# A change to a kernel

A Trainium2 kernel in raw Bass. Each change is traced through the code before it is run; then its result is given, and at the end why.

## The inputs

From the reference program:

~~~python
D_MODEL = 1024
BATCH = 1
SEQ = 512
DEPTH = 1
CHUNK = 64
SGU_BLOCK = 128
D_A = 1024
A_GROUPS = 8
A_GROUP_DIM = D_A // A_GROUPS
D_B = 1024
POOL_WINDOWS = (2, 4, 8, 16)
B_GROUPS = len(POOL_WINDOWS)
B_GROUP_DIM = D_B // B_GROUPS
D_C = 1024
CONV_WIDTH = 3
N_BRANCH = 3
SPLIT_SIZES = (D_A, D_A, D_A, D_B, D_B, D_C, D_C, D_C, D_C, N_BRANCH * D_MODEL)
N_IN = sum(SPLIT_SIZES)
SPLIT_OFFSETS = tuple(int(o) for o in np.cumsum(SPLIT_SIZES)[:-1])
RMS_EPS = 1e-6
LN_EPS = 1e-5
DEPTH_2 = 2
N_EVEN = (DEPTH_2 + 1) // 2
N_ODD = DEPTH_2 // 2
EPS = 1e-6
W_A = 1024
S5_GROUP = 16
S5_GROUPS = W_A // S5_GROUP
S5_STATE = 64
S5_DT_MIN = 1e-3
S5_DT_MAX = 1e-1
W_B = 1024
CONV_K = 31
EV_INNER = W_A + W_B
EV_IN = 2 * W_A + 3 * W_B
GLA_HEADS = 4
GLA_DV = 2048
GLA_DK = GLA_DV // 2
GLA_HK = GLA_DK // GLA_HEADS
GLA_HV = GLA_DV // GLA_HEADS
GLA_LOWRANK = 16
GLA_TAU = 16.0
GLA_CHUNK = 64
OD_IN = 2 * GLA_DK + 2 * GLA_DV + GLA_LOWRANK
_drawn_inputs = setup_inputs
def setup_inputs(seed=0):
    out = dict(first_inputs(seed))
    for name, value in second_inputs(seed + 1).items():
        if name != "x":
            out[name + "_2"] = value
    return out
def setup_inputs(seed=0):
    import zlib
    import numpy as np
    out = dict(_drawn_inputs(seed))
    spreads = {}
    factors = {'sgu_ln_g': 4.017,
     'sgu_ln_b': 8.0,
     'sgu_b': 3.22,
     'pool_b': 8.0,
     'conv_b': 8.0,
     's5_lambda_re_2': 200.0,
     's5_b_glu_2': 8.0,
     'conv_ln_b_2': 3.204,
     's5_lambda_im_2': 28.376,
     's5_log_dt_2': 30.528,
     's5_b_re_2': 38.88,
     's5_b_im_2': 39.656,
     's5_c_re_2': 39.024,
     's5_c_im_2': 38.84}
    for name, (base, spread) in spreads.items():
        noise = np.random.default_rng([zlib.crc32(name.encode()), seed]).standard_normal(out[name].shape)
        drawn = base * np.exp(spread * noise) if base else spread * noise
        out[name] = __import__('jax').numpy.asarray(drawn.astype(out[name].dtype))
    for name, factor in factors.items():
        out[name] = (out[name] * factor).astype(out[name].dtype)
    return out
~~~

## The kernel

This version passes the check below. Parts that the changes do not touch are left out, as marked.

~~~python
from contextlib import ExitStack
import numpy as np
import concourse.bass as bass
from concourse import mybir
F32 = mybir.dt.float32
F32R = mybir.dt.float32r
U32 = mybir.dt.uint32
ALU = mybir.AluOpType
ACT = mybir.ActivationFunctionType
P = 128
SEQ = 512
D = 1024
KT = D // P
TT = SEQ // P
NC = 512
RING = 4
SGU_GROUPS = 8
CHUNK = 64
POOL_WINDOWS = (2, 4, 8, 16)
PPAD = 16
CONV_K = 31
CPAD = CONV_K - 1
RMS_EPS = 1e-6
LN_EPS = 1e-5
S5_GROUP = 16
S5_STATE = 64
SEG, SEG_CH = 8, 16
T4 = 4
NCH = SEQ // T4
FB = 8
PAIRS = D // (2 * S5_GROUP)
PP = PAIRS - 8
HEADS = 4
HK = 256
HV = 512
LOWRANK = 16
GLA_TAU = 16.0
GCH = SEQ // CHUNK
TWO_PI = 2.0 * np.pi
PI_A = 6.28125
PI_B = float(np.float32(np.floor((TWO_PI - PI_A) * 2 ** 21) / 2 ** 21))
PI_C = float(np.float32(TWO_PI - PI_A - PI_B))
ROUND = 12582912.0
VEC = {n: i for i, n in enumerate(
    ["norm_g", "pool_b", "pool_scale", "conv_w0", "conv_w1", "conv_w2", "conv_b", "norm_pre0", "norm_pre1",
     "b_glu", "conv_b_2", "ln_g2", "ln_b2", "b_pw", "gla_norm_g"])}
VEC_CONV = 16
N_VEC = VEC_CONV + CONV_K
JOBS = []
def _add(name, chunks=0, side=0, a=0, d=0, lo=None):
    JOBS.append((name, chunks, side, a, d, lo))
def _section(name, a=0, d=0, chunks=4):
    for u in range(2):
        _add(f"{name}.{u}", chunks, 0, a, d)
# ... lines 55 to 110 left out
NAMES = [j[0] for j in JOBS]
def _sum(column, upto):
    return sum(j[column] for j in JOBS[:upto])
def chunks_before(name):
    return _sum(1, NAMES.index(name))
def used_after(name):
    return _sum(1, NAMES.index(name) + 1)
def side_after(name, k=0):
    i = NAMES.index(name)
    return _sum(2, i) + (k if k else JOBS[i][2])
def act_after(name, k=0):
    i = NAMES.index(name)
    return _sum(3, i) + (k if k else JOBS[i][3])
def dve_after(name, k=0):
    i = NAMES.index(name)
    return _sum(4, i) + (k if k else JOBS[i][4])
UNITS = [j[0] for j in JOBS if j[1]]
N_STATIC = _sum(1, len(JOBS))
HEAD_CHUNKS = 16
V_AT, R_AT, QK_AT = 0, 4, 8
HST = 5
HSEQ_ACT, HSEQ_DVE = 6, 12
def out_at(last):
    return QK_AT if last else QK_AT + 4
def head_base(h):
    return h * HEAD_CHUNKS + (N_STATIC + 4)
def loaded(h, at, last=False):
    before = 16 * (N_STATIC // RING) + 32
    return h * 80 + before + {V_AT: 16, R_AT: 32, QK_AT: 48 if last else 64, QK_AT + 4: 80}[at]
W_IN = {n: i * D for i, n in enumerate(
    ["a_u", "a_v", "a_z", "b_p", "b_z", "c_h", "c_b", "c_c", "c_z", "g0", "g1", "g2"])}
EV_IN = {n: i * D for i, n in enumerate(["a_in", "a_z2", "b_val", "b_gate", "b_z2"])}
class Order:
    def __init__(self, eng, sem):
        self.eng, self.sem, self.n, self.base = eng, sem, 0, 0
    def inc(self, instruction):
        instruction.then_inc(self.sem, 1)
        self.n += 1
        return self.n
    def wait(self, n=None):
        self.eng.wait_ge(self.sem, self.base + (self.n if n is None else n))
def three_branch_s5_gla_kernel(nc, a, out):
    ctx = ExitStack()
    with ctx:
        def sem(name):
            return ctx.enter_context(nc.semaphore(name))
        at = {}
        start = nc.sbuf_base + -nc.sbuf_base % 32
        def region(name, size):
            at[name] = region.top
            region.top += size
# ... lines 162 to 167 left out
        ctx.enter_context(nc.sbuf_tensor("arena", [P, (region.top - nc.sbuf_base + 3) // 4], F32))
        def put(name, where, shape, dt=F32, skip=0):
            return nc.alloc_sbuf_tensor_at(name, [P, *shape], dt, offset=at[where] + skip, align_bytes=4)
        WR = put("WR", "WR", [RING, 2, NC])
        WH = put("WH", "WH", [RING, 2, NC], F32R)
        WL = put("WL", "WL", [RING, 2, NC], F32R)
        HH = put("HH", "HH", [KT, SEQ], F32R)
        HL = put("HL", "HL", [KT, SEQ], F32R)
        YH = put("YH", "YH", [KT, SEQ], F32R)
        YL = put("YL", "YL", [KT, SEQ], F32R)
        ident = put("ident", "ident", [P])
        PRM = put("PRM", "PRM", [8 * N_VEC])
        TMP = put("TMP", "TMP", [2, NC])
        XN0 = put("XN0", "R1", [TT, D])
        V = put("V", "R1", [TT, D])
        CH = put("CH", "R1", [KT, PPAD + SEQ])
        U = put("U", "R2", [KT, SEQ])
        X = put("X", "R3", [TT, D])
        WIN = put("WIN", "R3", [3, PPAD + SEQ])
        M = put("M", "R4", [KT, SEQ])
        XN1 = put("XN1", "R4", [TT, D])
        G = put("G", "R5", [KT, SEQ])
        LNROWS = put("LNROWS", "R5", [2, D])
        SGW = put("SGW", "R5", [SGU_GROUPS, P], skip=8192)
        SGWT = put("SGWT", "R6", [SGU_GROUPS, P])
        SGB = put("SGB", "R6", [SGU_GROUPS, P], skip=4096)
        PW = put("PW", "R6", [4, 2, 256])
        FROW = put("FROW", "R6", [D])
        PR = put("PR", "R6", [3, P])
        GRE = put("GRE", "YH", [PAIRS, 5, S5_GROUP])
        GNI = put("GNI", "YH", [PAIRS, 5, S5_GROUP], skip=10240)
        TM = put("TM", "YH", [PAIRS, 64], skip=20480)
        CRAW = put("CRAW", "YH", [2, 4, P], skip=28672)
        KS = put("KS", "YH", [PAIRS // 2, T4, S5_GROUP], skip=28672)
        WST = put("WST", "R4", [2, PAIRS, T4, S5_GROUP])
        BRAW = put("BRAW", "R5", [2, PAIRS, S5_GROUP], skip=12288)
        WTS = put("WTS", "R3", [2, PAIRS, 64])
        PT = put("PT", "R3", [2, PAIRS, S5_GROUP])
        DT2 = put("DT2", "R3", [PAIRS, 64], skip=4096)
        LS = put("LS", "R6", [20, PAIRS], skip=1536)
        LAM = put("LAM", "LAM", [3, PAIRS])
        DCOL = put("DCOL", "SMALL", [PAIRS])
        INVC = put("INVC", "SMALL", [PPAD], skip=128)
        MJ = put("MJ", "SMALL", [4], skip=192)
# ... lines 212 to 214 left out
        STAT = put("STAT", "SMALL", [4, 4], skip=272)
        BNA = put("BNA", "SMALL", [4, 2], skip=336)
        EPS = put("EPS", "SMALL", [2], skip=368)
        BNS = put("BNS", "R6", [TT, 2, 6])
        CP = put("CP", "R1", [KT, CPAD + SEQ])
        UT = put("UT", "R2", [PAIRS, NCH])
        YA = put("YA", "R2", [KT, SEQ])
        WT = [put("WT_re", "R3", [PAIRS, P]), put("WT_im", "R5", [PAIRS, P])]
        VT = [put("VT_0", "R3", [2, PAIRS // 2, P]), put("VT_1", "HL", [2, PAIRS // 2, P])]
        T6 = [put("T6_0", "R5", [PAIRS // 2, P], skip=8192), put("T6_1", "R6", [PAIRS // 2, P])]
        X1 = put("X1", "R3", [TT, D])
        AS = put("AS", "R4", [2, 32, T4, S5_GROUP])
        AZ = put("AZ", "R4", [KT, SEQ])
        BZ = put("BZ", "R5", [KT, SEQ])
        XN2 = put("XN2", "R5", [TT, D])
        MU = put("MU", "R6", [SEQ])
        RS = put("RS", "R6", [SEQ])
        ONES = put("ONES", "R6", [P], skip=2048)
        GLUV = put("GLUV", "R6", [2, NC], skip=4096)
        GATEV = put("GATEV", "R4", [2, NC])
        SQ = put("SQ", "R3", [KT, SEQ])
        TAB = put("TAB", "R6", [2, PAIRS, SEG_CH])
        LAM64 = put("LAM64", "R6", [3, PAIRS], skip=4096)
        Q0 = put("Q0", "R6", [2, PAIRS, SEG_CH // 2], skip=4608)
        SEG1 = put("SEG1", "R5", [2, PAIRS, SEG])
        SEG2 = put("SEG2", "R5", [2, PAIRS, SEG], skip=2048)
        SEGV = put("SEGV", "R5", [2, 2, PAIRS - PP, SEG], skip=4096)
        FIX = put("FIX", "R5", [2, FB, SEG - 1, SEG_CH - 1])
        PROW0 = put("PROW0", "YL", [D])
        S = put("S", "YH", [2, PAIRS, NCH])
        YT = put("YT", "HH", [T4, D])
        YO = put("YO", "R2", [TT, D])
        YO2 = put("YO2", "R2", [TT, D])
        QK = put("QK", "R1", [4, SEQ])
        BC = put("BC", "R1", [2, SEQ], skip=8192)
        ET = put("ET", "R1", [2, SEQ], skip=12288)
        LWR = put("LWR", "R4", [KT, LOWRANK], skip=8192)
        LWH = put("LWH", "R4", [KT, P], F32R)
        LWL = put("LWL", "R4", [KT, P], F32R, skip=4096)
        QD = put("QD", "R4", [2, SEQ])
        KE = put("KE", "R4", [2, SEQ], skip=4096)
        KD1 = put("KD1", "R4", [2, TT, CHUNK], skip=8192)
        KTK = put("KTK", "R4", [TT, 2, P], skip=12288)
        PROW1 = put("PROW1", "R4", [D])
        V2 = put("V2", "R5", [TT, HV])
        RR = put("RR", "R5", [4, SEQ], skip=8192)
        ATS = put("ATS", "R6", [TT, P])
        CMASK = put("CMASK", "R6", [P], skip=2048)
        SMASK = put("SMASK", "R6", [2 * SEQ], skip=2560)
        GU = put("GU", "R6", [HK], skip=6656)
        LR = put("LR", "TMP", [SEQ])
        DEC = put("DEC", "TMP", [2, GCH], skip=2048)
        DD = put("DD", "TMP", [2, TT], skip=2112)
        OH = put("OH", "YH", [4, SEQ], F32R)
        OL = put("OL", "YH", [4, SEQ], F32R, skip=8192)
        ST = put("ST", "YL", [2, 2, HV])
        ON = put("ON", "YL", [TT, HV], skip=8192)
        KX = put("KX", "YL", [2, SEQ], skip=8192)
        QX = put("QX", "YL", [2, SEQ], skip=12288)
        PS = ctx.enter_context(nc.psum_tensor("PS", [P, 8, NC], F32))
        def bank(name, m):
            return PS[:, 4 * (NAMES.index(name) % 2) + m, :]
        d_wt = nc.dram_tensor("d_wt", [P, 2, PAIRS, P], F32, kind="Internal").ap()
        d_g = nc.dram_tensor("d_g", [P, 2, PAIRS, P], F32, kind="Internal").ap()
        d_tm = nc.dram_tensor("d_tm", [P, PAIRS, P], F32, kind="Internal").ap()
        d_x1 = nc.dram_tensor("d_x1", [SEQ, D], F32, kind="Internal").ap()
# ... lines 281 to 299 left out
        pool_rep = sem("pool_rep")
        sgw_masked = sem("sgw_masked")
        tmp_free = sem("tmp_free")
        ya_ready, d_ready, yb_ready, pads = sem("ya_ready"), sem("d_ready"), sem("yb_ready"), sem("pads")
        cpads = sem("cpads")
        x1_done, xn1, sq1, std1, sq2, std2 = (sem(n) for n in (
            "x1_done", "xn1", "sq1", "std1", "sq2", "std2"))
        states, conv_done = sem("states"), sem("conv_done")
        dve_states = sem("dve_states")
        carried, states_fixed = sem("carried"), sem("states_fixed")
        ya_final, z_cent, z_sq, z_norm, z_act, ones_in = (sem(n) for n in (
            "ya_final", "z_cent", "z_sq", "z_norm", "z_act", "ones_in"))
        sq3, std3, x2_done, sq4, std4, xn2 = (sem(n) for n in ("sq3", "std3", "x2_done", "sq4", "std4", "xn2"))
        lw_in, lw_zero, lw_hi, lw_lo, gla_consts = (sem(n) for n in (
            "lw_in", "lw_zero", "lw_hi", "lw_lo", "gla_consts"))
        gu_in = sem("gu_in")
        e_abs, g_scan, e_q, e_ke, e_d, dec_in, qd_done, kx_done, qx_done = (sem(n) for n in (
            "e_abs", "g_scan", "e_q", "e_ke", "e_d", "dec_in", "qd_done", "kx_done", "qx_done"))
        lr_out, g_out, kt_out, sc_out, d_out, o_out, ot_out = (sem(n) for n in (
# ... lines 319 to 327 left out
        def col(name, kt, n=1):
            c = 8 * VEC[name] + kt
            return PRM[:, c:c + n]
        def tokens(dram):
            return dram.rearrange("(t p) d -> p t d", p=P)
        def correction(b, ri, q, slot):
            seg = S[:, :, FB * b:FB * b + FB, :].rearrange("p r g (s j) -> p r g s j", j=SEG_CH)
            shape = [P, FB, SEG - 1, SEG_CH - 1]
            return (FIX[:, slot], seg[:, ri, :, 1:SEG, 0:SEG_CH - 1],
                    TAB[:, q, FB * b:FB * b + FB, 0:SEG_CH - 1].unsqueeze(2).to_broadcast(shape),
                    seg[:, ri ^ q, :, 0:SEG - 1, SEG_CH - 1:SEG_CH].to_broadcast(shape),
                    ALU.subtract if (ri, q) == (0, 1) else ALU.add)
        x_d = tokens(a["x"][0])
        ctx.enter_context(nc.allow_non_contiguous_dma(reason="small S5 tables, loaded once"))
        block = ctx.enter_context(nc.Block())
        @block.sync
        def _(sp):
# ... lines 345 to 350 left out
            for name, n in rows:
                src = a[name][0] if name == "conv_w" else a[name]
                sp.dma_start(PR[r0:r0 + 8 * n, 0, :], src.rearrange("k (r p) -> (k r) p", p=P)).then_inc(prm_in, 16)
                r0 += 8 * n
# ... lines 355 to 358 left out
            def halves_out(dst, src, which):
                for g in range(2):
                    half = slice(64 * g, 64 * g + 64)
                    sp.dma_start(dst[half, :, half], src(half)).then_inc(which, 16)
            def chunk(n, src, first=False):
                slot = n % RING
                if n >= RING:
                    sp.wait_ge(w_lo, n - RING + 1)
                sp.dma_start(WR[:, slot, :, :], src.rearrange("(k p) n -> p k n", p=P)).then_inc(w_loaded[slot], 16)
            def c_tables():
                for i, name in enumerate(("s5_c_re_2", "s5_c_im_2")):
                    src = a[name][0].rearrange("(t r g) p n -> r g p t n", r=8, g=2)
                    for r in range(8):
                        for g in range(2):
                            sp.dma_start(CRAW[16 * r:16 * r + 16, i, :, 64 * g:64 * g + 64], src[r, g]).then_inc(c_in, 16)
            def unit(name, src, col0):
                for q in range(4):
                    chunk(chunks_before(name) + q, src[q * 2 * P:(q + 1) * 2 * P, col0:col0 + NC])
            def section(name, src, col0, rows=D):
                n0 = chunks_before(name + ".0")
                per = rows // (2 * P)
                if n0 < RING:
                    for u in range(2):
                        if u:
                            c_tables()
                        for q in range(per):
                            chunk(n0 + u * per + q, src[q * 2 * P:(q + 1) * 2 * P, col0 + u * NC:col0 + (u + 1) * NC])
                    return
                with sp.Fori(0, 2) as u:
                    for q in range(per):
                        slot = q % RING
                        sp.wait_ge(w_lo, u * per + (n0 + q - RING + 1))
                        sp.dma_start(WR[:, slot, :, :],
                                     src[q * 2 * P:(q + 1) * 2 * P, bass.ds(u * NC + col0, NC)]
                                     .rearrange("(k p) n -> p k n", p=P)).then_inc(w_loaded[slot], 16)
# ... lines 394 to 408 left out
            sp.wait_ge(banks_dve, dve_after("w_t.3"))
            for ri in range(2):
                halves_out(d_wt[:, ri], lambda h: WTS[h, ri, :, :], s5_out)
            section("b_p", w_in, W_IN["b_p"])
            sp.wait_ge(lagged, 2)
# ... lines 414 to 438 left out
            sp.wait_ge(m_acc, 16)
            for ri in range(2):
                sp.dma_start(WT[ri][:, :, :].rearrange("p r n -> p (r n)"), d_wt[:, ri].rearrange("p r n -> p (r n)")).then_inc(wt_in, 16)
            section("a_in", ev_in, EV_IN["a_in"])
            unit("b_val.1", ev_in, EV_IN["b_val"] + NC)
            unit("b_gate.1", ev_in, EV_IN["b_gate"] + NC)
            sp.wait_ge(side_done, side_after("s5_z.3"))
            def vt_in_half(i):
                sp.dma_start(VT[i][:, :, :, :].rearrange("p r g n -> p r (g n)"),
                             d_g[:, :, 16 * i:16 * i + 16, :].rearrange("p r g n -> p r (g n)")).then_inc(vt_in, 16)
            def t6_in_half(i):
                sp.dma_start(T6[i][:, :, :].rearrange("p g n -> p (g n)"),
                             d_tm[:, 16 * i:16 * i + 16, :].rearrange("p g n -> p (g n)")).then_inc(t6_in, 16)
            vt_in_half(0)
            t6_in_half(0)
            section("a_z2", ev_in, EV_IN["a_z2"])
            section("b_z2", ev_in, EV_IN["b_z2"])
            unit("glu.0", a["s5_w_glu_2"][0], 0)
            sp.wait_ge(states_fixed, 2)
            t6_in_half(1)
            sp.wait_ge(weights_used, used_after("b_z2.1"))
            vt_in_half(1)
            unit("glu.1", a["s5_w_glu_2"][0], NC)
            ev_out = a["ev_w_out_2"][0]
            section("ev_a", ev_out[0:D, :], 0)
            sp.wait_ge(sq_used, KT)
            sp.dma_start(X1[:, :, :], tokens(d_x1)).then_inc(x1_in, 16)
            sp.wait_ge(ya_final, 8)
# ... lines 467 to 472 left out
            def head_chunk(n, j, pieces):
                sp.wait_ge(w_lo, n + (j - RING + 1))
                for c0, width, src in pieces:
                    sp.dma_start(WR[:, j % RING, :, c0:c0 + width],
                                 src.rearrange("(k p) n -> p k n", p=P)).then_inc(w_loaded[j % RING], 16)
            def in_rows(q, col, width):
                return od_in[q * 2 * P:(q + 1) * 2 * P, bass.ds(col, width)]
            def qk_in(n, h):
                for q in range(4):
                    head_chunk(n, q, [(0, HK, in_rows(q, h * HK, HK)), (HK, HK, in_rows(q, h * HK + HEADS * HK, HK))])
            def gu_rows(h):
                sp.dma_start(GU[0:LOWRANK, :], a["gla_w_gate_up_2"][0][:, bass.ds(h * HK, HK)]).then_inc(gu_in, 16)
                sp.dma_start(GU[LOWRANK:LOWRANK + 1, :], a["gla_b_gate_2"][0:1, bass.ds(h * HK, HK)]).then_inc(gu_in, 16)
# ... lines 486 to 511 left out
        def _(pool):
            seq = Order(pool, pool_seq)
            pool.memset(TMP[:, :, :], 0.0).then_inc(zeroed, 1)
            for i, name in enumerate(("s5_b_re_2", "s5_b_im_2")):
                pool.dma_start(BRAW[:, i, :, :], a[name][0].rearrange("(r g) n q -> (g n) r q", g=2)).then_inc(b_in, 16)
            seq.inc(pool.memset(ident[:, :], 0.0))
# ... lines 518 to 532 left out
            def tt(o, x, y, op):
                seq.wait()
                return seq.inc(pool.tensor_tensor(o, x, y, op))
            def ts(o, x, s1, s2, op0, op1):
                seq.wait()
                return seq.inc(pool.tensor_scalar(o, x, s1, s2, op0, op1))
# ... lines 539 to 580 left out
            def wide(row):
                return row.unsqueeze(2).to_broadcast([P, PAIRS, S5_GROUP])
# ... lines 583 to 585 left out
            def cmul(ore, oim, xre, xim, yre, yim, signs=(ALU.subtract, ALU.add)):
                tt(P0, xre, yre, ALU.mult)
                tt(P1, xim, yim, ALU.mult)
                tt(ore, P0, P1, signs[0])
                tt(P0, xim, yre, ALU.mult)
                tt(P1, xre, yim, ALU.mult)
                tt(oim, P0, P1, signs[1])
# ... lines 593 to 617 left out
            def dcol():
                return DCOL[:, :].unsqueeze(2).to_broadcast([P, PAIRS, 64])
            def eye(half):
                return ident[:, 64 * half:64 * half + 64].unsqueeze(1).to_broadcast([P, PAIRS, 64])
# ... lines 622 to 628 left out
            for ri in range(2):
                pool.tensor_copy(WST[:, ri, :, 0:T4 - 1, :],
                                 WST[:, ri, :, T4 - 1:T4, :].to_broadcast([P, PAIRS, T4 - 1, S5_GROUP])).then_inc(pool_rep, 1)
            pool.wait_ge(side_done, side_after("sgu.1"))
            pool.memset(CH[:, :, 0:PPAD], 0.0).then_inc(pads, 1)
# ... lines 634 to 644 left out
            n = 1
            while n < SEG_CH:
                by = [TAB[:, i, :, n - 1:n].to_broadcast([P, PAIRS, n]) for i in range(2)]
                x = [TAB[:, i, :, 0:n] for i in range(2)]
                q0, q1 = Q0[:, 0, :, 0:n], Q0[:, 1, :, 0:n]
                for i, (y0, y1, op) in enumerate(((by[0], by[1], ALU.subtract), (by[1], by[0], ALU.add))):
                    tt(q0, x[0], y0, ALU.mult)
                    tt(q1, x[1], y1, ALU.mult)
                    tt(TAB[:, i, :, n:2 * n], q0, q1, op)
                n *= 2
            for i in range(2):
                ts(LAM64[:, i, :].unsqueeze(2), TAB[:, i, :, SEG_CH - 1:SEG_CH], 1.0, None, ALU.mult, ALU.bypass)
            ts(LAM64[:, 2, :].unsqueeze(2), TAB[:, 1, :, SEG_CH - 1:SEG_CH], -1.0, None, ALU.mult, ALU.bypass)
            seq.wait()
            pool.wait_ge(banks_act, act_after("s5_z.3"))
            SV = S[:, :, :, :].rearrange("p r g (s j) -> p r g s j", j=SEG_CH)
            per_step = 4
            first = seq.n
            def chunk_of(v, j):
                return v[:, :, :, :, bass.ds(j, 1)].rearrange("p r g s j -> p r g (s j)")
            with pool.Fori(0, SEG_CH - 1) as j:
                seq.base, seq.n = j * per_step, first
                now, nxt = chunk_of(SV[:, :, 0:PP], j), chunk_of(SV[:, :, 0:PP], j + 1)
                nre, nim = chunk_of(SV[:, 0:1, 0:PP], j + 1), chunk_of(SV[:, 1:2, 0:PP], j + 1)
                pool.wait_ge(states, j + 1)
                seq.inc(pool.tensor_tensor(SEG1[:, :, 0:PP, :], LAM[:, 0:1, 0:PP].unsqueeze(3).to_broadcast([P, 2, PP, SEG]), now, ALU.mult))
                seq.inc(pool.tensor_tensor(SEG2[:, :, 0:PP, :], LAM[:, 1:3, 0:PP].unsqueeze(3).to_broadcast([P, 2, PP, SEG]), now, ALU.mult))
                seq.wait()
                seq.inc(pool.tensor_tensor(nxt, nxt, SEG1[:, :, 0:PP, :], ALU.add))
# ... lines 674 to 676 left out
                assert seq.n - first == per_step
            seq.base, seq.n = 0, first + per_step * (SEG_CH - 1)
            pool.wait_ge(states, SEG_CH)
            pool.wait_ge(dve_states, 1)
            for g in range(1, SEG):
                now, nxt = [S[:, :, :, SEG_CH * k - 1:SEG_CH * k] for k in (g, g + 1)]
                tt(ST1[:, :, :].unsqueeze(3), LAM64[:, 0:1, :].to_broadcast([P, 2, PAIRS]).unsqueeze(3), now, ALU.mult)
                tt(ST2[:, :, :].unsqueeze(3), LAM64[:, 1:3, :].unsqueeze(3), now, ALU.mult)
                tt(nxt, nxt, ST1[:, :, :].unsqueeze(3), ALU.add)
                tt(nxt[:, 1:2], nxt[:, 1:2], ST2[:, 0:1, :].unsqueeze(3), ALU.add)
                seq.wait()
                o = pool.tensor_tensor(nxt[:, 0:1], nxt[:, 0:1], ST2[:, 1:2, :].unsqueeze(3), ALU.add)
                if g < SEG - 1:
                    seq.inc(o)
                else:
                    o.then_inc(carried, 1)
            pool.wait_ge(carried, 1)
            for b in range(PAIRS // FB - 1):
                for q in range(2):
                    fix, into, by, end, op = correction(b, 0, q, 0)
                    tt(fix, by, end, ALU.mult)
                    seq.wait()
                    o = pool.tensor_tensor(into, into, fix, op)
                    if q == 0 or b < PAIRS // FB - 2:
                        seq.inc(o)
                    else:
                        o.then_inc(states_fixed, 1)
            pool.wait_ge(sq_used, KT)
            pool.wait_ge(z_norm, KT)
            pool.wait_ge(tmp_free, 32)
            seq.inc(pool.memset(CMASK[:, :], 1.0))
            seq.inc(pool.memset(ATS[:, :, :], 0.0))
            seq.inc(pool.memset(SMASK[:, :], 1.0))
            seq.inc(pool.memset(LR[0:32, :], 1.0))
            seq.wait()
            seq.inc(pool.affine_select(out=CMASK[:, :], in_=CMASK[:, :], compare_op=ALU.is_ge, fill=0.0, base=0,
# ... lines 713 to 720 left out
        def _(act):
# ... lines 722 to 729 left out
            def split(count=4):
                for n in range(state["chunk"], min(state["chunk"] + count, N_STATIC)):
                    act.wait_ge(w_loaded[n % RING], 16 * (n // RING + 1))
                    if n >= RING:
                        act.wait_ge(weights_used, n - RING + 1)
                    act.activation(WH[:, n % RING, :, :], WR[:, n % RING, :, :], ACT.Copy).then_inc(w_hi, 1)
                state["chunk"] = min(state["chunk"] + count, N_STATIC)
            def rms_tile(x, t, junk, sq, std):
                act.activation(junk, x, ACT.Square, accum_out=STAT[:, 0, t:t + 1]).then_inc(sq, 1)
                act.wait_ge(sq, t + 1)
                act.activation(STAT[:, 1, t:t + 1], STAT[:, 0, t:t + 1], ACT.Sqrt, scale=1.0 / D, bias=EPS[:, 0:1]).then_inc(std, 1)
            def turned(job, kt0, vec, before=None):
                for m in range(4):
                    act.wait_ge(side_done, side_after(job, m + 1))
                    act.activation(HH[:, kt0 + m, :], bank(job, m), ACT.Copy, scale=col(vec, kt0 + m)).then_inc(h_hi, 1)
            def hsplit(n, j0, count, value):
                for j in range(j0, j0 + count):
                    act.wait_ge(w_loaded[j % RING], value)
                    act.wait_ge(weights_used, n + (j - RING + 1))
                    act.activation(WH[:, j % RING, :, :], WR[:, j % RING, :, :], ACT.Copy).then_inc(w_hi, 1)
            def evac(job, outs, func, waits=None, inc=banks_act, **kw):
                act.wait_ge(weights_used if job in UNITS else side_done,
                            used_after(job) if job in UNITS else side_after(job))
                for m, o in enumerate(outs):
                    if waits:
                        waits(m)
                    extra = {k: v(m) for k, v in kw.items()}
                    act.activation(o, bank(job, m), func, **extra).then_inc(inc, 1)
            def via_tmp(job, func, to=TMP, **kw):
                act.wait_ge(weights_used, used_after(job))
                for m in range(4):
                    if state["hi"] >= 2:
                        act.wait_ge(tmp_free, state["hi"] - 1)
                    extra = {k: v(m) for k, v in kw.items()}
                    act.activation(to[:, state["hi"] % 2, :], bank(job, m), func, **extra).then_inc(banks_act, 1)
                    state["hi"] += 1
            def y_halves(ready, count, src, kts):
                for kt in kts:
                    act.wait_ge(ready, count(kt))
                    act.activation(YH[:, kt, :], src(kt), ACT.Copy).then_inc(y_hi, 1)
# ... lines 770 to 792 left out
            def v_free(m):
                act.wait_ge(side_done, side_after("h_t.1"))
# ... lines 795 to 927 left out
            split()
            via_tmp("b_gate.1", ACT.Sigmoid, GATEV)
            split()
            act.wait_ge(tmp_free, 24)
            evac("a_z2.0", [AZ[:, m, :] for m in range(4)], ACT.Silu)
            split()
            evac("a_z2.1", [AZ[:, 4 + m, :] for m in range(4)], ACT.Silu)
            split()
            split()
            act.wait_ge(states_fixed, 2)
            evac("b_z2.0", [BZ[:, m, :] for m in range(4)], ACT.Silu)
            act.wait_ge(side_done, side_after("s5_y.0"))
            evac("b_z2.1", [BZ[:, 4 + m, :] for m in range(4)], ACT.Silu)
            for i in range(2):
                act.wait_ge(side_done, side_after(f"s5_y.{i}"))
                for m in range(4):
                    kt = 4 * i + m
                    dst = YT[:, :, kt * P:(kt + 1) * P].rearrange("c t (x q) -> c x t q", q=S5_GROUP)
                    act.activation(dst, bank(f"s5_y.{i}", m).rearrange("p (x t q) -> p x t q", x=8, t=T4),
# ... lines 947 to 952 left out
            def ya_halves(kts):
                for kt in kts:
                    act.wait_ge(ya_final, kt + 1)
                    act.activation(HH[:, kt, :], YA[:, kt, :], ACT.Copy).then_inc(h_hi, 1)
# ... lines 957 to 1007 left out
            A, B = [PS[:, m, :] for m in range(4)], [PS[:, 4 + m, :] for m in range(4)]
            def qk_out(n, banks):
                act.wait_ge(weights_used, n)
                for m in range(4):
                    act.activation(QK[:, m, :], banks[m], ACT.Copy).then_inc(qk_copied, 1)
# ... lines 1013 to 1072 left out
        def _(dve):
            seq = Order(dve, dve_seq)
            state = {"chunk": 0, "via": 0}
            def split(count=4):
                for n in range(state["chunk"], min(state["chunk"] + count, N_STATIC)):
                    s = n % RING
                    dve.wait_ge(w_hi, n + 1)
                    dve.tensor_tensor(WL[:, s, :, :], WR[:, s, :, :], WH[:, s, :, :].bitcast(F32),
                                      ALU.subtract).then_inc(w_lo, 1)
                state["chunk"] = min(state["chunk"] + count, N_STATIC)
            def done(job):
                dve.wait_ge(weights_used if job in UNITS else side_done,
                            used_after(job) if job in UNITS else side_after(job))
            def tile_done(job, t, n0):
                if t < TT - 1:
                    dve.wait_ge(tiles_done, n0 + t + 1)
                else:
                    dve.wait_ge(weights_used, used_after(job))
            def rstd_tile(t):
                seq.inc(dve.reciprocal(STAT[:, 3, t:t + 1], STAT[:, 1, t:t + 1]))
                seq.wait()
            def rstd(k):
                seq.inc(dve.reciprocal(STAT[:, 3, :], STAT[:, k, :]))
                seq.wait()
            def turned(job, kt0, vec, version):
                for m in range(4):
                    kt = kt0 + m
                    dve.wait_ge(h_hi, 8 * version + kt + 1)
                    dve.scalar_tensor_tensor(HL[:, kt, :], bank(job, m), col(vec, kt), HH[:, kt, :].bitcast(F32),
                                             ALU.mult, ALU.subtract).then_inc(h_lo, 1)
            def hsplit(n, j0, count):
                for j in range(j0, j0 + count):
                    s = j % RING
                    dve.wait_ge(w_hi, n + (j + 1))
                    dve.tensor_tensor(WL[:, s, :, :], WR[:, s, :, :], WH[:, s, :, :].bitcast(F32),
                                      ALU.subtract).then_inc(w_lo, 1)
            def y_low(version, src, kts):
                for kt in kts:
                    dve.wait_ge(y_hi, 8 * version + kt + 1)
                    dve.tensor_tensor(YL[:, kt, :], src(kt), YH[:, kt, :].bitcast(F32), ALU.subtract).then_inc(y_lo, 1)
            def h_low(version, src, kts):
                for kt in kts:
                    dve.wait_ge(h_hi, 8 * version + kt + 1)
                    dve.tensor_tensor(HL[:, kt, :], src(kt), HH[:, kt, :].bitcast(F32), ALU.subtract).then_inc(h_lo, 1)
            def times_tmp(dsts, src=TMP):
                for i, (job, m, d) in enumerate(dsts):
                    dve.wait_ge(banks_act, act_after(job, m + 1))
                    dve.tensor_tensor(d, d, src[:, state["via"] % 2, :], ALU.mult).then_inc(tmp_free, 1)
                    state["via"] += 1
# ... lines 1122 to 1159 left out
            for i in range(4):
                done(f"w_t.{i}")
                for ri in range(2):
                    dve.tensor_copy(WTS[64:P, ri, 8 * i:8 * i + 8, :],
                                    bank(f"w_t.{i}", 2 * ri + 1)[64:P, :].rearrange("p (r n) -> p r n", r=8)).then_inc(banks_dve, 1)
            split()
            split()
# ... lines 1167 to 1181 left out
            def sgu_out(i):
                done(f"sgu.{i}")
                for m in range(4):
                    g = 4 * i + m
                    dve.tensor_tensor(TMP[:, m % 2, :].rearrange("p (n i) -> p n i", i=P),
                                      bank(f"sgu.{i}", m).rearrange("p (n i) -> p n i", i=P),
                                      SGB[:, g, :].unsqueeze(1).to_broadcast([P, TT, P]), ALU.add).then_inc(banks_dve, 1)
                    dve.wait_ge(banks_dve, dve_after(f"sgu.{i}", m + 1))
                    dve.tensor_tensor(U[:, g, :], U[:, g, :], TMP[:, m % 2, :], ALU.mult).then_inc(ya_ready, 1)
# ... lines 1191 to 1249 left out
            def merge(job, u, version=None):
                done(job)
                for m in range(4):
                    kt = 4 * u + m
                    dve.tensor_tensor(TMP[:, m % 2, :], bank(job, m), G[:, kt, :], ALU.mult).then_inc(banks_dve, 1)
                    dve.wait_ge(banks_dve, dve_after(job, m + 1))
                    dve.tensor_tensor(M[:, kt, :], M[:, kt, :], TMP[:, m % 2, :], ALU.add).then_inc(m_acc, 1)
                    if version and m:
                        h_low(version, lambda kt: M[:, kt, :], [kt - 1])
                if version:
                    h_low(version, lambda kt: M[:, kt, :], [4 * u + 3])
# ... lines 1261 to 1330 left out
            def taps():
                for kt0 in range(0, KT, 2):
                    for k in range(CONV_K):
                        for s in range(2):
                            yield kt0 + s, k, s
            todo = list(taps())
            conv = {"i": 0}
            def step_ops():
# ... lines 1339 to 1343 left out
                last = None
                for j in range(SEG_CH - 1):
                    now, nxt = sv[:, :, :, :, j], sv[:, :, :, :, j + 1]
                    if last:
# ... lines 1348 to 1362 left out
                    yield
                    seq.wait(max(second, third) if j < SEG_CH - 2 else None)
                    o = dve.tensor_tensor(nxt[:, 0:1], nxt[:, 0:1], w2[:, 1:2], ALU.add)
                    if j < SEG_CH - 2:
                        last = seq.inc(o)
                    else:
                        o.then_inc(dve_states, 1)
                    yield
            def convolve(n, steps=None):
                for kt, k, s in todo[conv["i"]:conv["i"] + n]:
                    w = PRM[:, 8 * (VEC_CONV + k) + kt:8 * (VEC_CONV + k) + kt + 1]
                    if k == 0:
                        if kt >= 2:
                            dve.wait_ge(conv_done, kt - 1)
                        conv[s] = seq.inc(dve.tensor_scalar(TMP[:, s, :], CP[:, kt, 0:SEQ], w, col("conv_b_2", kt), ALU.mult, ALU.add))
                    else:
                        seq.wait(conv[s])
                        last = k == CONV_K - 1
                        o = dve.scalar_tensor_tensor(CP[:, kt, CPAD:] if last else TMP[:, s, :], CP[:, kt, k:k + SEQ], w,
                                                     TMP[:, s, :], ALU.mult, ALU.add)
                        if last:
                            o.then_inc(conv_done, 1)
                        else:
                            conv[s] = seq.inc(o)
                    conv["i"] += 1
                    if steps:
                        next(steps, None)
            dve.wait_ge(tmp_free, 20)
            dve.wait_ge(m_acc, 16)
            def split_convolve(n, steps=None):
                for q in range(4):
                    convolve(n // 4, steps)
                    split(1)
            split_convolve(24)
            split_convolve(24)
            convolve(44)
            steps = step_ops()
            split_convolve(20, steps)
            split_convolve(12, steps)
            times_tmp([("b_gate.1", m, CP[:, 4 + m, CPAD:]) for m in range(4)], GATEV)
            dve.wait_ge(tmp_free, 24)
            split_convolve(20, steps)
            split_convolve(24, steps)
            for _ in steps:
                pass
            split_convolve(24)
            dve.wait_ge(carried, 1)
            steps = [(b, 1, q) for b in range(PAIRS // FB) for q in range(2)] + [(PAIRS // FB - 1, 0, q) for q in range(2)]
            for k, (b, ri, q) in enumerate(steps):
                if k >= 4 and k % 2 == 0 and k < 10:
                    split(1)
                fix, into, by, end, op = correction(b, ri, q, 1)
                seq.wait()
                seq.inc(dve.tensor_tensor(fix, by, end, ALU.mult))
                seq.wait()
                o = dve.tensor_tensor(into, into, fix, op)
                if k < len(steps) - 1:
                    seq.inc(o)
                else:
                    o.then_inc(states_fixed, 1)
            split(1)
            convolve(30)
            for i in range(2):
                for m in range(4):
                    kt = 4 * i + m
                    dve.wait_ge(y_hi, 24 + kt + 1)
                    src = bank(f"y_t.{i}", m).rearrange("p (t c) -> p t c", t=T4)
                    seq.inc(dve.tensor_copy(YA[:, kt, :].rearrange("p (c t) -> p t c", t=T4), src))
                    dve.tensor_tensor(YL[:, kt, :].rearrange("p (c t) -> p t c", t=T4), src,
                                      YH[:, kt, :].bitcast(F32).rearrange("p (c t) -> p t c", t=T4), ALU.subtract).then_inc(y_lo, 1)
            dve.wait_ge(side_done, side_after("s5_y.1"))
            dve.memset(ONES[:, :], 1.0 / D).then_inc(ones_in, 1)
            seq.wait()
            split_convolve(24)
            convolve(len(todo))
            for u in range(2):
                if u:
# ... lines 1440 to 1486 left out
            def x2_norm(t):
                dve.wait_ge(std4, t + 1)
                rstd_tile(t)
                dve.tensor_scalar(XN2[:, t, :], X1[:, t, :], STAT[:, 3, t:t + 1], None, ALU.mult).then_inc(xn2, 1)
# ... lines 1491 to 1510 left out
            A, B = [PS[:, m, :] for m in range(4)], [PS[:, 4 + m, :] for m in range(4)]
            hsplit(head_base(0), V_AT, 2)
            seq0 = seq.n
            def chunks4(v):
                return v.rearrange("p k (t c i) -> p k t c i", c=2, i=CHUNK)
# ... lines 1516 to 1559 left out
                def scale_rr(m):
                    dve.tensor_scalar(RR[:, m, :], RR[:, m, :], col("gla_norm_g", m), None, ALU.mult).then_inc(rr_in, 1)
# ... lines 1562 to 1623 left out
        def _(pe):
            state = {"n": 0}
            def free(name, skip=True):
                i = NAMES.index(name)
                if i < 2:
                    return
                prev = JOBS[i - 2]
                if _sum(3, i - 1):
                    pe.wait_ge(banks_act, _sum(3, i - 1))
                if _sum(4, i - 1):
                    pe.wait_ge(banks_dve, _sum(4, i - 1))
                if prev[5]:
                    pe.wait_ge(h_lo if prev[5][0] == "h" else y_lo, prev[5][1])
            halves = ((0, 0), (0, 1), (1, 0))
            def unit(n0, out_banks, acts, kt_ready, rows, tok=None, slot0=0, per=4, chunks=None, bank_ready=None,
                     by_tile=False):
                if by_tile:
                    for m in range(4):
                        for q in range(4):
                            if m == 0:
                                pe.wait_ge(w_lo, n0 + (q + 1))
                            for kk in range(2):
                                kt = 2 * q + kk
                                if m == 0:
                                    kt_ready(kt)
                                for i, (wi, ai) in enumerate(halves):
                                    mm = pe.matmul(out_banks[m], tok(acts(kt)[ai], m), (WH, WL)[wi][:, q, kk, :],
                                                   start=(kt == 0 and i == 0), stop=(kt == KT - 1 and i == 2))
                            if m == 3:
                                mm.then_inc(weights_used, 1)
                            elif q == 3:
                                mm.then_inc(tiles_done, 1)
                    return
                for q in chunks or range(per):
                    s = (slot0 + q) % RING
                    pe.wait_ge(w_lo, n0 + (q + 1))
                    for kk in range(2):
                        kt = 2 * q + kk
                        kt_ready(kt)
                        for m in range(4):
                            if bank_ready and kt == 0:
                                bank_ready(m)
                            for i, (wi, ai) in enumerate(halves):
                                w, x = (WH, WL)[wi], acts(kt)[ai]
                                if rows:
                                    st, mv = tok(x, m), w[:, s, kk, :]
                                else:
                                    st, mv = w[:, s, kk, m * P:(m + 1) * P], x
                                mm = pe.matmul(out_banks[m], st, mv, start=(kt == 0 and i == 0), stop=(kt == 2 * per - 1 and i == 2))
                    mm.then_inc(weights_used, 1)
            def tile(x, m):
                return x[:, m * P:(m + 1) * P]
            def strided(x, m):
                return x.rearrange("p (c j) -> p j c", j=T4)[:, m, :]
            def acts_of(hi, lo):
                return lambda kt: (hi[:, kt, :], lo[:, kt, :])
            def ready(s, version):
                return lambda kt: pe.wait_ge(s, 8 * version + min(kt, 7) + 1)
            H, Y = acts_of(HH, HL), acts_of(YH, YL)
            def section(name, acts, r, rows=False, tok=tile, per=4, units=(0, 1), by_tile=False):
                for u in units:
                    job = f"{name}.{u}"
                    free(job)
                    unit(chunks_before(job), [bank(job, m) for m in range(4)], acts, r if u == 0 else (lambda kt: None),
                         rows, tok, per=per, by_tile=by_tile and u == 1)
            def run(names, acts, r):
# ... lines 1690 to 1696 left out
                for p in prev:
                    if p:
                        pe.wait_ge(h_lo if p[0] == "h" else y_lo, p[1])
                with pe.Fori(0, len(names)) as s:
                    for u in range(2):
# ... lines 1702 to 1707 left out
            def turn(job, srcs, sem_=None):
                free(job)
                for m, four in enumerate(srcs):
                    for t, (src, wait) in enumerate(four):
                        if wait:
                            wait()
                        mm = pe.transpose(bank(job, m)[:, t * P:(t + 1) * P], src, ident[:, :])
                    mm.then_inc(side_done, 1)
            def turn_tokens(job, x, kt0, s):
                turn(job, [[(x[:, t, (kt0 + m) * P:(kt0 + m + 1) * P], lambda t=t: pe.wait_ge(s, t + 1)) for t in range(TT)]
                           for m in range(4)])
# ... lines 1719 to 1753 left out
            for i in range(2):
                free(f"k.{i}")
                for r in range(8):
                    for m in range(4):
                        oc, g = 2 * i + m // 2, m % 2
                        pr, half = 8 * oc + r, slice(64 * g, 64 * g + 64)
                        for ri, lags in enumerate((GRE, GNI)):
                            mm = pe.matmul(bank(f"k.{i}", m)[half, r * 64:(r + 1) * 64],
                                           WST[half, ri, pr, :, :].rearrange("p j q -> p (j q)"),
                                           lags[half, pr, 0:T4, :].rearrange("p l q -> p (l q)"),
                                           start=(ri == 0), stop=(ri == 1))
                mm.then_inc(side_done, 1)
            pe.wait_ge(v_done, 4)
# ... lines 1767 to 1814 left out
            for i in range(4):
                free(f"s5_z.{i}")
                pe.wait_ge(banks_act, act_after("s5_t.0" if i < 2 else "s5_t.1"))
                for m in range(4):
                    for r in range(4):
                        pr = 8 * i + 4 * (m % 2) + r
                        mm = pe.matmul(bank(f"s5_z.{i}", m)[:, r * P:(r + 1) * P], WT[m // 2][:, pr, :], UT[:, pr, :],
                                       start=True, stop=True)
                mm.then_inc(side_done, 1)
            section("b_val", H, ready(h_lo, 2), units=(1,))
            section("b_gate", H, ready(h_lo, 2), units=(1,))
            section("a_z2", H, ready(h_lo, 2))
            section("b_z2", H, ready(h_lo, 2))
            pe.wait_ge(states_fixed, 2)
            for i in range(2):
                free(f"s5_y.{i}")
                pe.wait_ge(t6_in, 16 * (i + 1))
                pe.wait_ge(vt_in, 16 * (i + 1))
                for r in range(PAIRS // 2):
                    pr = 16 * i + r
                    o = bank(f"s5_y.{i}", r // 4)[:, (r % 4) * P:(r % 4 + 1) * P]
                    pe.matmul(o, UT[:, pr, :], T6[i][:, r, :], start=True, stop=False)
                    pe.matmul(o, S[:, 0, pr, :], VT[i][:, 0, r, :], start=False, stop=False)
                    mm = pe.matmul(o, S[:, 1, pr, :], VT[i][:, 1, r, :], start=False, stop=True)
                mm.then_inc(side_done, 1)
            for i in range(2):
# ... lines 1841 to 1860 left out
            A, B = [PS[:, m, :] for m in range(4)], [PS[:, 4 + m, :] for m in range(4)]
# ... lines 1862 to 1866 left out
            for kt in range(KT):
                for i, (wi, ai) in enumerate(halves):
                    mm = pe.matmul(A[0], (LWH, LWL)[wi][:, kt, :], (HH, HL)[ai][:, kt, :],
                                   start=(kt == 0 and i == 0), stop=(kt == KT - 1 and i == 2))
            mm.then_inc(lr_out, 1)
            unit(N_STATIC, B, H, nowait, False, chunks=(3,))
            pe.wait_ge(banks_act, act_after("lr"))
            def head(h, last):
# ... lines 1875 to 1901 left out
                def delta(t):
                    for k in range(2):
                        mm = pe.matmul(B[2 * (t % 2) + k], KTK[:, t, k, :], V2[:, t, :], start=True, stop=True)
                    mm.then_inc(d_out, 1)
# ... lines 1906 to 1933 left out
                O = acts_of(OH, OL)
                o_ready = lambda kt: pe.wait_ge(o_lo, h * 4 + (kt + 1))
                free_b = None if last else lambda m: pe.wait_ge(qk_copied, h * 4 + (4 + m + 1))
                if last:
                    pe.wait_ge(st_done, h * HST + HST)
# ... lines 1939 to 1944 left out
def kernel(**inputs):
# ... lines 1946 to 1951 left out
    for name in inputs:
        v = _np.ascontiguousarray(inputs[name])
        arrays[f"in_{name}_dram"] = v
        args[name] = nc.dram_tensor(f"in_{name}_dram", v.shape, _mybir.dt.from_np(v.dtype), kind="ExternalInput").ap()
    out = nc.dram_tensor("out_0_dram", (1, SEQ, D), _mybir.dt.float32, kind="ExternalOutput").ap()
# ... lines 1957 to 1960 left out
~~~

## The check

Each version is built for the chip and then run in the instruction-level simulator with its race detector on. The run must end, and the outputs must be finite and agree with the reference within bounds. A version can fail by a data race, a semaphore race, a deadlock, NaN or inf, wrong values, a read of memory that it has not written, or a refusal by the build. The simulator fills memory that was never written with NaN and refuses most reads of bytes that still belong to an earlier tile. The race detector takes semaphore waits and drains, with what follows from them, as order. Queue order serves between TensorE's matmuls and transposes, except in the row-tile case below; on another engine it does not order a compute instruction's write after an earlier compute instruction's read, whatever the distance. It also counts as data races, when nothing orders them, two engines on one PSUM bank and 32-partition quadrant, reads included; two matmuls from different row tiles of one tiling mode into one bank and quadrant; and two Pool instructions in which different Q7 cores both read or both write the same 16 partitions, the cores being counted from each operand's start partition. A wait on an engine's compute instruction covers its earlier compute instructions. Most reads of SBUF or PSUM bytes last written under another tensor's name are refused, padding included.

## Change 1, to the kernel above

~~~diff
--- before.py
+++ after.py
@@ -27,7 +27,10 @@
 SEG, SEG_CH = 8, 16
 T4 = 4
 NCH = SEQ // T4
-FB = 8
+FB = 4
+FIX_POOL = [(b, 0) for b in range(6)]
+FIX_DVE = [(b, 1) for b in range(8)] + [(6, 0), (7, 0)]
+FIX_HALF = 4
 PAIRS = D // (2 * S5_GROUP)
 PP = PAIRS - 8
 HEADS = 4
@@ -239,7 +242,7 @@
         SEG1 = put("SEG1", "R5", [2, PAIRS, SEG])
         SEG2 = put("SEG2", "R5", [2, PAIRS, SEG], skip=2048)
         SEGV = put("SEGV", "R5", [2, 2, PAIRS - PP, SEG], skip=4096)
-        FIX = put("FIX", "R5", [2, FB, SEG - 1, SEG_CH - 1])
+        FIX = put("FIX", "R6", [2, FB, SEG - 1, SEG_CH - 1], skip=4608)
         PROW0 = put("PROW0", "YL", [D])
         S = put("S", "YH", [2, PAIRS, NCH])
         YT = put("YT", "HH", [T4, D])
@@ -306,7 +309,7 @@
             "x1_done", "xn1", "sq1", "std1", "sq2", "std2"))
         states, conv_done = sem("states"), sem("conv_done")
         dve_states = sem("dve_states")
-        carried, states_fixed = sem("carried"), sem("states_fixed")
+        carried, fixed_pool, fixed_dve = sem("carried"), sem("fixed_pool"), sem("fixed_dve")
         ya_final, z_cent, z_sq, z_norm, z_act, ones_in = (sem(n) for n in (
             "ya_final", "z_cent", "z_sq", "z_norm", "z_act", "ones_in"))
         sq3, std3, x2_done, sq4, std4, xn2 = (sem(n) for n in ("sq3", "std3", "x2_done", "sq4", "std4", "xn2"))
@@ -454,7 +457,8 @@
             section("a_z2", ev_in, EV_IN["a_z2"])
             section("b_z2", ev_in, EV_IN["b_z2"])
             unit("glu.0", a["s5_w_glu_2"][0], 0)
-            sp.wait_ge(states_fixed, 2)
+            sp.wait_ge(fixed_pool, 2)
+            sp.wait_ge(fixed_dve, 2)
             t6_in_half(1)
             sp.wait_ge(weights_used, used_after("b_z2.1"))
             vt_in_half(1)
@@ -691,16 +695,17 @@
                 else:
                     o.then_inc(carried, 1)
             pool.wait_ge(carried, 1)
-            for b in range(PAIRS // FB - 1):
+            for n, (b, ri) in enumerate(FIX_POOL):
                 for q in range(2):
-                    fix, into, by, end, op = correction(b, 0, q, 0)
+                    fix, into, by, end, op = correction(b, ri, q, 0)
                     tt(fix, by, end, ALU.mult)
                     seq.wait()
                     o = pool.tensor_tensor(into, into, fix, op)
-                    if q == 0 or b < PAIRS // FB - 2:
+                    if q and n in (FIX_HALF - 1, len(FIX_POOL) - 1):
+                        o.then_inc(fixed_pool, 1)
+                        pool.wait_ge(fixed_pool, 1 + (n > FIX_HALF))
+                    else:
                         seq.inc(o)
-                    else:
-                        o.then_inc(states_fixed, 1)
             pool.wait_ge(sq_used, KT)
             pool.wait_ge(z_norm, KT)
             pool.wait_ge(tmp_free, 32)
@@ -934,7 +939,7 @@
             evac("a_z2.1", [AZ[:, 4 + m, :] for m in range(4)], ACT.Silu)
             split()
             split()
-            act.wait_ge(states_fixed, 2)
+            act.wait_ge(carried, 1)
             evac("b_z2.0", [BZ[:, m, :] for m in range(4)], ACT.Silu)
             act.wait_ge(side_done, side_after("s5_y.0"))
             evac("b_z2.1", [BZ[:, 4 + m, :] for m in range(4)], ACT.Silu)
@@ -1405,23 +1410,22 @@
             split_convolve(24, steps)
             for _ in steps:
                 pass
-            split_convolve(24)
+            split_convolve(8)
             dve.wait_ge(carried, 1)
-            steps = [(b, 1, q) for b in range(PAIRS // FB) for q in range(2)] + [(PAIRS // FB - 1, 0, q) for q in range(2)]
-            for k, (b, ri, q) in enumerate(steps):
-                if k >= 4 and k % 2 == 0 and k < 10:
-                    split(1)
-                fix, into, by, end, op = correction(b, ri, q, 1)
-                seq.wait()
-                seq.inc(dve.tensor_tensor(fix, by, end, ALU.mult))
-                seq.wait()
-                o = dve.tensor_tensor(into, into, fix, op)
-                if k < len(steps) - 1:
-                    seq.inc(o)
-                else:
-                    o.then_inc(states_fixed, 1)
-            split(1)
-            convolve(30)
+            for n, (b, ri) in enumerate(FIX_DVE):
+                for q in range(2):
+                    fix, into, by, end, op = correction(b, ri, q, 1)
+                    seq.wait()
+                    seq.inc(dve.tensor_tensor(fix, by, end, ALU.mult))
+                    seq.wait()
+                    o = dve.tensor_tensor(into, into, fix, op)
+                    if q and n in (FIX_HALF - 1, len(FIX_DVE) - 1):
+                        o.then_inc(fixed_dve, 1)
+                        dve.wait_ge(fixed_dve, 1 + (n > FIX_HALF))
+                    else:
+                        seq.inc(o)
+            split()
+            convolve(46)
             for i in range(2):
                 for m in range(4):
                     kt = 4 * i + m
@@ -1825,9 +1829,10 @@
             section("b_gate", H, ready(h_lo, 2), units=(1,))
             section("a_z2", H, ready(h_lo, 2))
             section("b_z2", H, ready(h_lo, 2))
-            pe.wait_ge(states_fixed, 2)
             for i in range(2):
                 free(f"s5_y.{i}")
+                pe.wait_ge(fixed_pool, i + 1)
+                pe.wait_ge(fixed_dve, i + 1)
                 pe.wait_ge(t6_in, 16 * (i + 1))
                 pe.wait_ge(vt_in, 16 * (i + 1))
                 for r in range(PAIRS // 2):
~~~

### Trace

1. Hunks in the diff's order.
 - Constants: `FB` 8 to 4; `FIX_POOL` has 6 pairs, `FIX_DVE` 10, `FIX_HALF` is 4.
 - `FIX` moves from R5+0 to R6+4608, shape `[2, 4, 7, 15]`.
 - `states_fixed` becomes `fixed_pool` and `fixed_dve`.
 - SP waits for 2 on both before `t6_in_half(1)`.
 - Pool walks `FIX_POOL`, with two increments and own waits.
 - ACT waits on `carried` instead, before `b_z2.0` goes to BZ.
 - DVE: `split_convolve(8)`, then `FIX_DVE`, `split()`, `convolve(46)`.
 - PE: waits move inside the `s5_y` loop, value `i + 1`.

2. Coverage. `correction` takes groups 4b to 4b+3. Pool does ri 0 for b 0..5, groups 0..23. DVE does ri 1 for b 0..7, groups 0..31, then ri 0 for b 6 and 7, groups 24..31. Each (group, ri) is corrected once, with q 0 and 1. At Pool n=3, ri 0 of groups 0..15 is done; at DVE n=3, ri 1 of the same groups. `s5_y.0` reads `pr = 16 * i + r`, so 0..15. The halves match.

3. Semaphore values. Pool increments at n=3 and n=5 with q=1; its waits are `1 + (3 > 4)` = 1 and `1 + (5 > 4)` = 2. DVE increments at n=3 and n=9 and waits for 1 and 2. Each semaphore has a single producer, and the second increment follows the producer's own wait on the first. PE waits 1, then 2; SP waits 2. No wait can be met by a different increment.

4. Is the next `fix` write ordered after the add whose increment is not in `seq`? On Pool at n=4, `tt` does `seq.wait()`, which covers only the multiply before that add. The add still reads `FIX[:, 0]`. `pool.wait_ge(fixed_pool, 1 ...)` sits between them and closes this. DVE has `dve.wait_ge(fixed_dve, ...)` in the same place. For every other add, `seq.inc(o)` followed by the next `seq.wait()` gives order. Slots 0 and 1 keep the two engines apart.

5. Do blocks corrected at once disturb each other? Writes go to segments 1..7, j 0..14. The `end` operand is column j=15 of segments 0..6, which no correction writes. Pool's reads of the other component's end columns therefore meet no DVE write. While PE reads groups 0..15 in `s5_y.0`, later corrections write groups 16..31, which are other bytes. Before the fixes, `carried` brings both Pool's columns and, through `pool.wait_ge(dve_states, 1)`, DVE's state steps.

6. Space for FIX. 2·4·7·15·4 = 3360 bytes, R6+4608 to 7968. Slot 1 begins at 6288. T6_1 occupies R6 0..8192, so the region is large enough. TAB ends at 4096 and LAM64 at 4480; both are still read or recently read, and neither overlaps. Q0 is 4608..6656. Pool's last Q0 reads lie behind its `seq.wait()` calls, and DVE's first FIX write lies behind `dve.wait_ge(carried, 1)`.

7. Bytes 6656..7968 were not in Q0. Who used them before? SGB (4096..8192) was read by DVE in `sgu_out`, whose reads are covered by its `banks_dve` waits. PW (0..8192) was read by PE. Pool waits `banks_act` through `s5_z.3`; ACT evacuates those jobs after `side_done`, and a wait on a PE instruction covers the earlier ones. Then `carried` passes that order to DVE. The multiply writes each FIX slot before the add reads it, under FIX's own name.

8. Who writes R6 next? T6_1's DMA follows both waits for 2 on SP, so it cannot overwrite TAB or FIX in use. T6_0 is in R5 and was never over FIX. `ONES` follows `side_after("s5_y.1")`, and GLUV shares bytes that T6_1 covers, so its constraint is not new.

9. ACT now writes BZ m 0..3, R5 0..8192, while corrections run. The occupants are SEG1, SEG2 (0..4096) and SEGV (4096..5120). Pool's segment steps precede `carried`. DVE's SEGV reads precede `dve_states`, which Pool awaits before `carried`. ST1 and ST2 have left-out declarations, but all their printed uses precede the `carried` increment or are in the instruction that makes it. T6_0 at 8192 is not touched, and `b_z2.1` still waits for `s5_y.0`. WT_im was read by `s5_z`, earlier on PE than `b_z2.0`.

10. Deadlock? DVE's correction loop waits only on `carried`, its own `seq` and `fixed_dve`. Old batches in that span were three `split(1)` within the steps plus one after, so four chunks; the new `split()` takes four. `split_convolve(8)` still makes four splits with two taps each. So chunk totals agree. ACT performs two `split()` calls before its `carried` wait, which needs neither correction nor PE's `s5_y`. SP's `glu.0` loads need `w_lo` of the four preceding chunks, which no wait in the new code withholds. Should DVE's delayed batch make SP wait, DVE still arrives there freely, having already incremented `fixed_dve` to 2.

11. PE chain: `s5_y.0` needs `fixed_* >= 1`, T6_0 and VT_0; ACT then evacuates `b_z2.1`; `s5_y.1` needs that through `free`, plus SP's second halves. SP needs 2 on both semaphores and `b_z2.1` used on PE, which is earlier. No cycle.

12. Tap count. Before: 168 + 24 + 30 = 222; after: 168 + 8 + 46 = 222. Then 24 and the last 2 reach 248 = 8·31. The k=0 taps of kt 6 and 7, indices 186 and 187, now fall in `convolve(46)`; their waits `conv_done >= 5` and `>= 6` are met by taps 184 and 185 before them on DVE. TMP is untouched by corrections.

13. Does ACT or DVE overwrite S (which spans YH and YL) too early? DVE's YL writes wait on `y_hi`, tied to the `y_t` jobs, which PE issues after `s5_y.1`. That job waits for 2 on both semaphores, so all corrections and S reads precede. The Trainium skill's PSUM page states that matmuls complete in program order, which supports the PE part. Part of ACT's code there is left out, but the printed PE order suffices.

14. Legality: the operands are now `[P, 4, 7, 15]` SBUF views on full partitions, the same rank as before, and Pool touches no PSUM. `n` and the dropped `steps` are rebound in places where the printed code no longer needs them. Left-out lines might name `states_fixed`; nothing printed does after the diff.

15. Weighing: the riskiest new access is ACT's early BZ write into R5, closed by `act.wait_ge(carried, 1)` together with FIX's move to R6. Next is PE's early read of S groups 0..15, closed by the per-half waits. No fault was found; the forecast is that the version passes.

Verdict before the run: it passes the check (chance of passing: 90 in 100).

### Result

The version passed the check.

## Why change 1 passed

A near version failed with a semaphore race:

~~~text
SemaphoreRace: Pool (I-1874) increments semaphore 179:states_fixed from 1 to 2 and is not ordered after DVE (I-4886)'s wait for it >= 1, which can be met by DVE (I-4884) (incremented it to 1) and also by this update: on hardware the wait may pass after either.
~~~

From that version to this one:

~~~diff
--- before.py
+++ after.py
@@ -310,5 +310,5 @@
         states, conv_done = sem("states"), sem("conv_done")
         dve_states = sem("dve_states")
-        carried, states_fixed = sem("carried"), sem("states_fixed")
+        carried, fixed_pool, fixed_dve = sem("carried"), sem("fixed_pool"), sem("fixed_dve")
         ya_final, z_cent, z_sq, z_norm, z_act, ones_in = (sem(n) for n in (
             "ya_final", "z_cent", "z_sq", "z_norm", "z_act", "ones_in"))
@@ -458,5 +458,6 @@
             section("b_z2", ev_in, EV_IN["b_z2"])
             unit("glu.0", a["s5_w_glu_2"][0], 0)
-            sp.wait_ge(states_fixed, 4)
+            sp.wait_ge(fixed_pool, 2)
+            sp.wait_ge(fixed_dve, 2)
             t6_in_half(1)
             sp.wait_ge(weights_used, used_after("b_z2.1"))
@@ -702,6 +703,6 @@
                     o = pool.tensor_tensor(into, into, fix, op)
                     if q and n in (FIX_HALF - 1, len(FIX_POOL) - 1):
-                        o.then_inc(states_fixed, 1)
-                        pool.wait_ge(states_fixed, 1)
+                        o.then_inc(fixed_pool, 1)
+                        pool.wait_ge(fixed_pool, 1 + (n > FIX_HALF))
                     else:
                         seq.inc(o)
@@ -1420,6 +1421,6 @@
                     o = dve.tensor_tensor(into, into, fix, op)
                     if q and n in (FIX_HALF - 1, len(FIX_DVE) - 1):
-                        o.then_inc(states_fixed, 1)
-                        dve.wait_ge(states_fixed, 1)
+                        o.then_inc(fixed_dve, 1)
+                        dve.wait_ge(fixed_dve, 1 + (n > FIX_HALF))
                     else:
                         seq.inc(o)
@@ -1831,5 +1832,6 @@
             for i in range(2):
                 free(f"s5_y.{i}")
-                pe.wait_ge(states_fixed, 2 * (i + 1))
+                pe.wait_ge(fixed_pool, i + 1)
+                pe.wait_ge(fixed_dve, i + 1)
                 pe.wait_ge(t6_in, 16 * (i + 1))
                 pe.wait_ge(vt_in, 16 * (i + 1))
~~~

The easiest place to break is the signalling of the half-way point. Pool and DVE finish groups 0..15 independently, and neither order nor distance between them is fixed. In the near version both used `states_fixed`, and each then waited for 1. The message shows DVE's wait `>= 1`, which DVE's own I-4884 can meet, with Pool's I-1874 raising the count from 1 to 2 unordered after that wait. The wait guards the reuse of `FIX[:, 1]` by the next multiply, so an increment from Pool says nothing about DVE's add.

Here `o.then_inc(fixed_dve, 1)` is met by `dve.wait_ge(fixed_dve, 1 + (n > FIX_HALF))`, and Pool has the same pair on `fixed_pool`. Each semaphore has one producer, which waits for 1 before it raises 2. The rule behind the message: an increment that a `>=` wait did not count, but that the wait could also be met by, must be ordered after the wait or after the increments that the wait counted.

PE's old wait for 2 was also ambiguous: two Pool increments could meet it before DVE finished its half (not run). Now `pe.wait_ge(fixed_pool, i + 1)` and `pe.wait_ge(fixed_dve, i + 1)` require both. The SP waits for 2 on each likewise keep `t6_in_half(1)` behind all corrections, so TAB and FIX in R6 are free when T6_1 lands.

The trace in hindsight. The forecast was right. Step 3 decided it, with step 4 for the reuse of each FIX slot. The recount agrees: FIX takes 3360 bytes, R6 4608 to 7968, slot 1 from 6288; taps total 168 + 8 + 46 = 222 as before, then 24 and 2 make 248. Four steps lean on left-out lines. Step 7 names PE as the reader of PW and relies on ACT's evacuation of the `s5_z` jobs, neither of which is printed. Step 13 takes the adjacency of YH and YL and the place of the `y_t` jobs on PE from unprinted code, so its "the printed PE order suffices" is more than the page shows. Step 11 assumes the job order behind `free`, and step 9 the place of ST1 and ST2. The pass settles these for the checker; it settles nothing about the chip.

To carry over. When work that two engines finish independently is signalled in stages, check for each intermediate wait which increments can meet it; a count shared by both engines does not tell whose stage is done, while one semaphore per producer, each waited on, does.
